# Earlier start for the GpSimd weight-combination loop and a reshuffled residual-split step in the fast gate/up product pipeline

A Trainium2 kernel in raw Bass, reviewed for correctness before it was run.

## The reference

~~~python
import jax, jax.numpy as jnp
from jax import lax
import numpy as np
D_MODEL = 1024
BATCH = 1
SEQ = 512
DEPTH = 1
DEC_BATCH = 8
DEC_SEQ = 8
PAST_LEN = 2048
PAGE_SIZE = 128
HEAD_DIM = 64
D_ATTN = D_MODEL // 2
N_HEADS = D_ATTN // HEAD_DIM
N_KV_HEADS = N_HEADS // 4
GQA_GROUP = N_HEADS // N_KV_HEADS
KV_DIM = N_KV_HEADS * HEAD_DIM
N_BRANCH = 3
CMP_LEN = 32
CMP_STRIDE = 16
CMP_HIDDEN = HEAD_DIM
SEL_BLOCK = 64
N_SEL = 16
WINDOW = 512
ROT_DIM = HEAD_DIM // 4
ROPE_THETA = 500000.0
D_CONV = D_MODEL - D_ATTN
CONV_W = 3
D_MIX = D_ATTN + D_CONV
D_FF = ((8 * D_MODEL + 3 * 256 - 1) // (3 * 256)) * 256
N_IN = D_ATTN + 2 * N_BRANCH * KV_DIM + N_BRANCH * N_HEADS + 3 * D_CONV
Q_BLOCK = 64
EPS = 1e-6
NEG_INF = -1e30
SEL_BONUS = 1e3
kernel_name = 'hymba_nsa_shortconv_adaln_step'
def rmsnorm(x, g):
    xf = x.astype(jnp.float32)
    y = xf * lax.rsqrt(jnp.mean(xf * xf, axis=-1, keepdims=True) + EPS)
    return (y * g.astype(jnp.float32)).astype(x.dtype)
def rope(x, pos):
    half = ROT_DIM // 2
    inv = ROPE_THETA ** (-jnp.arange(half, dtype=jnp.float32) * 2.0 / ROT_DIM)
    ang = pos.astype(jnp.float32)[:, None] * inv[None, :]
    cos = jnp.cos(ang)[:, None, :].astype(x.dtype)
    sin = jnp.sin(ang)[:, None, :].astype(x.dtype)
    x1, x2 = x[..., :half], x[..., half:ROT_DIM]
    return jnp.concatenate([x1 * cos - x2 * sin, x2 * cos + x1 * sin, x[..., ROT_DIM:]], axis=-1)
def masked_softmax(s, mask):
    s = jnp.where(mask, s, NEG_INF)
    m = jnp.max(s, axis=-1, keepdims=True)
    e = jnp.where(mask, jnp.exp(s - m), 0.0)
    return e / jnp.maximum(jnp.sum(e, axis=-1, keepdims=True), 1e-30)
def adaln(c, w_ada, b_ada):
    mod = jax.nn.silu(c) @ w_ada + b_ada
    return jnp.split(mod[:, None, :], 6, axis=-1)
def modulate(x, g, shift, scale):
    return rmsnorm(x, g) * (1.0 + scale) + shift
def project(h, pos, w_in, q_norm_g, k_norm_g):
    b, t, _ = h.shape
    sizes = [D_ATTN] + [KV_DIM] * 6 + [N_BRANCH * N_HEADS] + [D_CONV] * 3
    offs = np.cumsum(sizes)[:-1].tolist()
    q, kc, vc, ks, vs, kw, vw, g, hc, bg, cg = jnp.split(h @ w_in, offs, axis=-1)
    heads = lambda z: z.reshape(b, t, -1, HEAD_DIM)
    q = rope(rmsnorm(heads(q), q_norm_g), pos)
    ks = rope(rmsnorm(heads(ks), k_norm_g[1]), pos)
    kw = rope(rmsnorm(heads(kw), k_norm_g[2]), pos)
    gates = jax.nn.sigmoid(g).reshape(b, t, N_HEADS, N_BRANCH)
    u = cg * hc
    return q, heads(kc), heads(vc), ks, heads(vs), kw, heads(vw), gates, u, bg
def compress(rows, pe, w1, w2):
    b, t = rows.shape[:2]
    r_n = CMP_LEN // CMP_STRIDE
    n_ch = t // CMP_STRIDE
    nc = n_ch - r_n + 1
    chunks = rows[:, :n_ch * CMP_STRIDE].reshape(b, n_ch, CMP_STRIDE, N_KV_HEADS, HEAD_DIM)
    chunks = chunks.transpose(0, 1, 3, 2, 4).reshape(b, n_ch, N_KV_HEADS, CMP_STRIDE * HEAD_DIM)
    proj = jnp.einsum('bnkf,rfh->rbnkh', chunks, w1.reshape(r_n, CMP_STRIDE * HEAD_DIM, CMP_HIDDEN))
    pre = sum(proj[r][:, r:r + nc] for r in range(r_n)) + pe.reshape(-1) @ w1
    out = jax.nn.silu(pre) @ w2
    end = jnp.arange(nc) * CMP_STRIDE + CMP_LEN - 1
    return out, end
def compressed_tokens(kc_raw, vc_raw, k_gain, pe, w_ck1, w_ck2, w_cv1, w_cv2):
    kc, end = compress(kc_raw, pe, w_ck1, w_ck2)
    vc, _ = compress(vc_raw, pe, w_cv1, w_cv2)
    return rope(rmsnorm(kc, k_gain), end), vc, end
def to_blocks(rows):
    b, t = rows.shape[:2]
    ns = -(-t // SEL_BLOCK)
    rows = jnp.pad(rows, ((0, 0), (0, ns * SEL_BLOCK - t), (0, 0), (0, 0)))
    return rows.reshape(b, ns, SEL_BLOCK, N_KV_HEADS, HEAD_DIM).transpose(0, 3, 1, 2, 4)
def nsa_attend(q, q_pos, kc, vc, kc_end, ksb, vsb, kw, vw, kw_pos, gates):
    b, nq = q.shape[:2]
    scale = HEAD_DIM ** -0.5
    qh = q.reshape(b, nq, N_KV_HEADS, GQA_GROUP, HEAD_DIM).transpose(0, 2, 3, 1, 4)
    s = jnp.einsum('bkgqd,bnkd->bkgqn', qh, kc).astype(jnp.float32) * scale
    p_cmp = masked_softmax(s, kc_end[None, :] <= q_pos[:, None])
    o_cmp = jnp.einsum('bkgqn,bnkd->bkgqd', p_cmp.astype(vc.dtype), vc)
    ns = ksb.shape[2]
    blk = jnp.arange(ns)
    c_start = kc_end - (CMP_LEN - 1)
    overlap = ((c_start[:, None] < (blk[None, :] + 1) * SEL_BLOCK)
               & (c_start[:, None] + CMP_LEN > blk[None, :] * SEL_BLOCK)).astype(jnp.float32)
    imp = jnp.einsum('bkgqn,nj->bkqj', p_cmp, overlap)
    cur = (q_pos // SEL_BLOCK)[:, None]
    forced = (blk[None, :] == 0) | (blk[None, :] == cur) | (blk[None, :] == cur - 1)
    causal_blk = blk[None, :] * SEL_BLOCK <= q_pos[:, None]
    score = jnp.where(causal_blk, imp + SEL_BONUS * forced.astype(jnp.float32), NEG_INF)
    n_sel = min(N_SEL, ns)
    _, idx = lax.top_k(score, n_sel)
    take = jax.vmap(jax.vmap(lambda rows, i: rows[i]))
    k_sel = take(ksb, idx).reshape(b, N_KV_HEADS, nq, n_sel * SEL_BLOCK, HEAD_DIM)
    v_sel = take(vsb, idx).reshape(b, N_KV_HEADS, nq, n_sel * SEL_BLOCK, HEAD_DIM)
    pos_sel = (idx[..., None] * SEL_BLOCK + jnp.arange(SEL_BLOCK)).reshape(b, N_KV_HEADS, nq, n_sel * SEL_BLOCK)
    s = jnp.einsum('bkgqd,bkqmd->bkgqm', qh, k_sel).astype(jnp.float32) * scale
    p_slc = masked_softmax(s, (pos_sel <= q_pos[:, None])[:, :, None])
    o_slc = jnp.einsum('bkgqm,bkqmd->bkgqd', p_slc.astype(v_sel.dtype), v_sel)
    s = jnp.einsum('bkgqd,blkd->bkgql', qh, kw).astype(jnp.float32) * scale
    dist = q_pos[:, None] - kw_pos[None, :]
    p_win = masked_softmax(s, (dist >= 0) & (dist < WINDOW) & (kw_pos[None, :] >= 0))
    o_win = jnp.einsum('bkgql,blkd->bkgqd', p_win.astype(vw.dtype), vw)
    o = jnp.stack([o_cmp, o_slc, o_win], axis=-1)
    o = o.transpose(0, 3, 1, 2, 4, 5).reshape(b, nq, N_HEADS, HEAD_DIM, N_BRANCH)
    return jnp.einsum('bqhdc,bqhc->bqhd', o, gates.astype(o.dtype))
def short_conv(u, prev, w_conv):
    ext = jnp.concatenate([prev, u], axis=1)
    t = u.shape[1]
    y = sum(ext[:, k:k + t] * w_conv[k] for k in range(CONV_W))
    return y, ext[:, -(CONV_W - 1):]
def mix_out(o_attn, conv_y, attn_out_g, conv_out_g, w_o):
    b, t = conv_y.shape[:2]
    a = rmsnorm(o_attn.reshape(b, t, D_ATTN), attn_out_g)
    v = rmsnorm(conv_y, conv_out_g)
    return jnp.concatenate([a, v], axis=-1) @ w_o
def swiglu(h, w_gu, w_down):
    g, u = jnp.split(h @ w_gu, 2, axis=-1)
    return (jax.nn.silu(g) * u) @ w_down
def gather_past(pool, page_table, new_rows):
    b = page_table.shape[0]
    old = pool[page_table].reshape(b, -1, N_KV_HEADS, HEAD_DIM)
    return jnp.concatenate([old, new_rows], axis=1)
def setup_inputs(seed: int = 0) -> dict:
    key = jax.random.key(seed)
    k = jax.random.split(key, 32)
    n_pages = PAST_LEN // PAGE_SIZE
    n_pool = (5 * DEC_BATCH * n_pages + 3) // 4
    w_buf = min(WINDOW, PAST_LEN)
    def nrm(kk, shape, s=1.0):
        return jax.random.normal(kk, shape, jnp.float32) * s
    def gain(kk, shape):
        return 1.0 + 0.02 * jax.random.normal(kk, shape, jnp.float32)
    page_table = jax.random.permutation(k[0], n_pool)[:DEC_BATCH * n_pages].reshape(DEC_BATCH, n_pages).astype(jnp.int32)
    pool = (DEPTH, n_pool, PAGE_SIZE, N_KV_HEADS, HEAD_DIM)
    return {
        'x_prompt': nrm(k[1], (BATCH, SEQ, D_MODEL)),
        'x_sample': nrm(k[2], (DEC_BATCH, DEC_SEQ, D_MODEL)),
        'cache_k_cmp': nrm(k[3], pool),
        'cache_v_cmp': nrm(k[4], pool),
        'cache_k_slc': nrm(k[5], pool),
        'cache_v_slc': nrm(k[6], pool),
        'state_k_win': nrm(k[7], (DEPTH, DEC_BATCH, w_buf, N_KV_HEADS, HEAD_DIM)),
        'state_v_win': nrm(k[8], (DEPTH, DEC_BATCH, w_buf, N_KV_HEADS, HEAD_DIM)),
        'state_conv': nrm(k[9], (DEPTH, DEC_BATCH, CONV_W - 1, D_CONV)),
        'page_table': page_table,
        'c_prompt': nrm(k[10], (BATCH, D_MODEL)),
        'c_sample': nrm(k[11], (DEC_BATCH, D_MODEL)),
        'w_ada': nrm(k[12], (DEPTH, D_MODEL, 6 * D_MODEL), 0.5 * D_MODEL ** -0.5),
        'b_ada': nrm(k[13], (DEPTH, 6 * D_MODEL), 0.01),
        'ln1_g': gain(k[14], (DEPTH, D_MODEL)),
        'w_in': nrm(k[15], (DEPTH, D_MODEL, N_IN), D_MODEL ** -0.5),
        'q_norm_g': gain(k[16], (DEPTH, HEAD_DIM)),
        'k_norm_g': gain(k[17], (DEPTH, N_BRANCH, HEAD_DIM)),
        'pe_cmp': nrm(k[18], (DEPTH, CMP_LEN, HEAD_DIM), 0.1),
        'w_ck1': nrm(k[19], (DEPTH, CMP_LEN * HEAD_DIM, CMP_HIDDEN), (CMP_LEN * HEAD_DIM) ** -0.5),
        'w_ck2': nrm(k[20], (DEPTH, CMP_HIDDEN, HEAD_DIM), CMP_HIDDEN ** -0.5),
        'w_cv1': nrm(k[21], (DEPTH, CMP_LEN * HEAD_DIM, CMP_HIDDEN), (CMP_LEN * HEAD_DIM) ** -0.5),
        'w_cv2': nrm(k[22], (DEPTH, CMP_HIDDEN, HEAD_DIM), CMP_HIDDEN ** -0.5),
        'w_conv': nrm(k[23], (DEPTH, CONV_W, D_CONV), CONV_W ** -0.5),
        'attn_out_g': gain(k[24], (DEPTH, D_ATTN)),
        'conv_out_g': gain(k[25], (DEPTH, D_CONV)),
        'w_o': nrm(k[26], (DEPTH, D_MIX, D_MODEL), D_MIX ** -0.5),
        'ln2_g': gain(k[27], (DEPTH, D_MODEL)),
        'w_gu': nrm(k[28], (DEPTH, D_MODEL, 2 * D_FF), D_MODEL ** -0.5),
        'w_down': nrm(k[29], (DEPTH, D_FF, D_MODEL), D_FF ** -0.5),
    }
def reference(x_prompt, x_sample, cache_k_cmp, cache_v_cmp, cache_k_slc, cache_v_slc, state_k_win, state_v_win,
              state_conv, page_table, c_prompt, c_sample, w_ada, b_ada, ln1_g, w_in, q_norm_g, k_norm_g, pe_cmp,
              w_ck1, w_ck2, w_cv1, w_cv2, w_conv, attn_out_g, conv_out_g, w_o, ln2_g, w_gu, w_down):
    bp, tp = x_prompt.shape[:2]
    ts = x_sample.shape[1]
    past = page_table.shape[1] * cache_k_cmp.shape[2]
    wbuf = state_k_win.shape[2]
    pos_p = jnp.arange(tp)
    pos_s = past + jnp.arange(ts)
    xp, xs = x_prompt, x_sample
    per_layer = []
    for l in range(DEPTH):
        sh1, sc1, g1, sh2, sc2, g2 = adaln(c_prompt, w_ada[l], b_ada[l])
        q, kc_r, vc_r, ks, vs, kw, vw, gates, u, bg = project(modulate(xp, ln1_g[l], sh1, sc1), pos_p,
                                                              w_in[l], q_norm_g[l], k_norm_g[l])
        kc, vc, kc_end = compressed_tokens(kc_r, vc_r, k_norm_g[l, 0], pe_cmp[l], w_ck1[l], w_ck2[l], w_cv1[l], w_cv2[l])
        ksb, vsb = to_blocks(ks), to_blocks(vs)
        kwp = jnp.pad(kw, ((0, 0), (WINDOW, 0), (0, 0), (0, 0)))
        vwp = jnp.pad(vw, ((0, 0), (WINDOW, 0), (0, 0), (0, 0)))
        def prompt_block(s0):
            qc = lax.dynamic_slice_in_dim(q, s0, Q_BLOCK, 1)
            gc = lax.dynamic_slice_in_dim(gates, s0, Q_BLOCK, 1)
            kwc = lax.dynamic_slice_in_dim(kwp, s0, WINDOW + Q_BLOCK, 1)
            vwc = lax.dynamic_slice_in_dim(vwp, s0, WINDOW + Q_BLOCK, 1)
            q_pos = s0 + jnp.arange(Q_BLOCK)
            kw_pos = s0 - WINDOW + jnp.arange(WINDOW + Q_BLOCK)
            return nsa_attend(qc, q_pos, kc, vc, kc_end, ksb, vsb, kwc, vwc, kw_pos, gc)
        o = lax.map(prompt_block, jnp.arange(0, tp, Q_BLOCK))
        o = o.transpose(1, 0, 2, 3, 4).reshape(bp, tp, N_HEADS, HEAD_DIM)
        cy, p_conv_l = short_conv(u, jnp.zeros((bp, CONV_W - 1, D_CONV), u.dtype), w_conv[l])
        xp = xp + g1 * mix_out(o, bg * cy, attn_out_g[l], conv_out_g[l], w_o[l])
        xp = xp + g2 * swiglu(modulate(xp, ln2_g[l], sh2, sc2), w_gu[l], w_down[l])
        pw = min(WINDOW, tp)
        prompt_state = (kc_r, vc_r, ks, vs, kw[:, tp - pw:], vw[:, tp - pw:], p_conv_l)
        sh1, sc1, g1, sh2, sc2, g2 = adaln(c_sample, w_ada[l], b_ada[l])
        q, kc_r, vc_r, ks, vs, kw, vw, gates, u, bg = project(modulate(xs, ln1_g[l], sh1, sc1), pos_s,
                                                              w_in[l], q_norm_g[l], k_norm_g[l])
        kc, vc, kc_end = compressed_tokens(gather_past(cache_k_cmp[l], page_table, kc_r),
                                           gather_past(cache_v_cmp[l], page_table, vc_r),
                                           k_norm_g[l, 0], pe_cmp[l], w_ck1[l], w_ck2[l], w_cv1[l], w_cv2[l])
        ksb = to_blocks(gather_past(cache_k_slc[l], page_table, ks))
        vsb = to_blocks(gather_past(cache_v_slc[l], page_table, vs))
        kw_all = jnp.concatenate([state_k_win[l], kw], axis=1)
        vw_all = jnp.concatenate([state_v_win[l], vw], axis=1)
        kw_pos = past - wbuf + jnp.arange(wbuf + ts)
        o = nsa_attend(q, pos_s, kc, vc, kc_end, ksb, vsb, kw_all, vw_all, kw_pos, gates)
        cy, s_conv_l = short_conv(u, state_conv[l], w_conv[l])
        xs = xs + g1 * mix_out(o, bg * cy, attn_out_g[l], conv_out_g[l], w_o[l])
        xs = xs + g2 * swiglu(modulate(xs, ln2_g[l], sh2, sc2), w_gu[l], w_down[l])
        sample_state = (kc_r, vc_r, ks, vs, kw_all[:, ts:], vw_all[:, ts:], s_conv_l)
        per_layer.append(prompt_state + sample_state)
    (p_k_cmp, p_v_cmp, p_k_slc, p_v_slc, p_k_win, p_v_win, p_conv,
     s_k_cmp, s_v_cmp, s_k_slc, s_v_slc, s_k_win, s_v_win, s_conv) = [jnp.stack(z) for z in zip(*per_layer)]
    return (xp, xs, p_k_cmp, p_v_cmp, p_k_slc, p_v_slc, p_k_win, p_v_win, p_conv,
            s_k_cmp, s_v_cmp, s_k_slc, s_v_slc, s_k_win, s_v_win, s_conv)
_drawn_inputs = setup_inputs
def setup_inputs(seed=0):
    import zlib
    import numpy as np
    out = dict(_drawn_inputs(seed))
    spreads = {}
    factors = {'b_ada': 3.031,
     'q_norm_g': 6.967,
     'k_norm_g': 3.054,
     'attn_out_g': 8.0,
     'conv_out_g': 8.0,
     'ln2_g': 8.0}
    for name, (base, spread) in spreads.items():
        noise = np.random.default_rng([zlib.crc32(name.encode()), seed]).standard_normal(out[name].shape)
        drawn = base * np.exp(spread * noise) if base else spread * noise
        out[name] = __import__('jax').numpy.asarray(drawn.astype(out[name].dtype))
    for name, factor in factors.items():
        out[name] = (out[name] * factor).astype(out[name].dtype)
    return out
~~~

## The kernel before

This version passed the check below.

Parts that the change does not touch are left out, as marked.

~~~python
from contextlib import ExitStack
import concourse.bass as bass
import numpy as np
from concourse import mybir
ALU = mybir.AluOpType
ACT = mybir.ActivationFunctionType
AX = mybir.AxisListType.X
F32 = mybir.dt.float32
F32R = mybir.dt.float32r
I32 = mybir.dt.int32
U32 = mybir.dt.uint32
D = 1024
SEQ, NB, NQ = 512, 8, 8
TS = NB * NQ
TOK = SEQ + TS
HALF = TOK // 2
HD, NH, NKV, G = 64, 8, 2, 4
PAST = 2048
CH = PAST // 16
NC = CH - 1
PCH = SEQ // 16
PNC = PCH - 1
NF = 2816
NFT = NF // 128
NC1 = 30
NSEL_FREE = 13
LIFT, TIE = 2.0 ** 64, 1e-30
EPS = 1e-6
NEG = -1e30
QS = HD ** -0.5
WR = 4
CR = 4
TM = [128, 128, 128, 128, TS]
WIDE = TOK + TS
DN_ORDER = (4, 0, 1, 2, 3)
DN_KC = ((0, 1, 2, 3, 4, 5), (4, 3, 2, 1, 0, 5))
KEPT = NFT + 6
TQ, TKC, TVC, TKS, TVS, TKW, TVW, TG, TEND = 0, 512, 640, 768, 896, 1024, 1152, 1280, 1304
C_ID, C_P8, C_ROPE, C_ROPEC, C_CAUS, C_CMB, C_CM01, C_NEW, C_WIN, C_OVL, C_TRI, C_ONE, C_END = np.cumsum(
    [0, 128, 8, 80, 16, 512, 124, 124, 256, 512, 32, 900, 128]).tolist()
ADA_AT = {4: 0, 5: 1, 6: 2, 7: 3, 8: 4, 9: 5, 10: 6, 11: 7}
ADA1_AT = {2: 0, 3: 1, 5: 2, 6: 3, 8: 4, 9: 5, 11: 6, 13: 7}
X_AT = {8: (0, 1), 9: (2, 3), 10: (4,)}
FAST = [(f, m) for f in range(1, 4) for m in (1, 2)] + [(f, m) for f in range(1, 4) for m in (5, 6, 7, 4, 3)]
FAST += [(f, m) for f in range(4, NFT) for m in (1, 2, 5, 6, 7, 4, 3)]
NFAST = len(FAST)
PARTS = [(0, 1), (0, 2), (0, 0), (0, 3)] + FAST
AT = {x: q for q, x in enumerate(PARTS)}
NSLOT = len(PARTS)
MADE = {x: i + 1 for i, x in enumerate([(1, 7)] + [x for x in FAST if x[1] in (4, 5, 6, 7) and x != (1, 7)])}
SEGS = ((2, 0, 96), (3, 96, 224), (4, 224, 288))
SEG_HIGH = [(0, 4), (0, 8), (0, 5), (0, 6), (1, 4), (1, 8), (2, 8), (2, 4), (0, 7), (1, 5), (1, 7), (2, 5), (1, 6), (2, 7), (2, 6),
            (0, 3), (1, 3), (2, 3)]
SEG_LOW = [(0, 4), (0, 5), (0, 8), (1, 4), (1, 8), (2, 8), (2, 4), (1, 5), (2, 5), (0, 7), (1, 7), (2, 7), (0, 6), (1, 6), (2, 6),
           (0, 3), (1, 3), (2, 3)]
ADA_COLS = [(0, 2048), (3 * D, 2048), (2 * D, 1024), (5 * D, 1024)]
HEADS_AT_ONCE = (4, 2, 1, 1)
STEPS = [(t, br, tuple(range(i, i + HEADS_AT_ONCE[t]))) for t in range(4) for br in range(2) for i in range(0, G, HEADS_AT_ONCE[t])]
NST = len(STEPS)
FIRST = [[s for s in range(NST) if STEPS[s][0] == t][0] for t in range(4)] + [NST]
SOFT = [sum(NKV * len(x[2]) for x in STEPS[:s]) for s in range(NST + 1)]
LAG = 3
Q_TURN = {0: 1, 2: 2, 9: 3}
CMP_SCORE = {2: 1, 5: 2, 10: 3}
CMP_EXP = {3: 1, 6: 2, 11: 3}
CMP_NORM = {4: 1, 7: 2, 12: 3}
CMP_TURN = {2: 0, 5: 1, 8: 2, 14: 3}
CMP_VALUE = {3: 0, 6: 1, 9: 2, 16: 3}
OUT_SQUARE = {6: 0, 10: 1, 18: 2}
OUT_SUM = {7: 0, 11: 1, 19: 2}
OUT_COPY = {8: 0, 12: 1, 20: 2}
SAMPLE_HEADS = {2: 0, 3: 1}
CONV_INV, CONV_SCALE, SAMPLE_OUT = {5: 0, 6: 1, 8: 2, 9: 3}, {10: 0, 11: 1, 13: 2, 15: 3}, {9: 0, 11: 1, 13: 2}
SAMPLE_SQUARE, ADA_ROWS, MOD_TURN, MOD_COLS, GATES, ROOT = 15, 14, 17, 18, 17, 22
# ... lines 75 to 108 left out
def plan_banks():
# ... lines 110 to 180 left out
    for t in range(6):
        if t < 5:
            ring.append(("wo", 1, t))
        if 1 <= t < 5:
            ring += [("hT", t - 1, h) for h in range(2)]
    keys = [("gu",) + x for x in FAST]
    keys = [("gp", 0), ("gp", 1)] + keys[:2] + [("gp", 2), ("gp", 3)] + keys[2:]
    last = [(("hT", 4, 0), 5)] + [(key, (6, 7, 2, 3, 4, 0, 1, 5)[i % 8]) for i, key in enumerate(keys)]
# ... lines 189 to 210 left out
def decoder_kernel(nc, a, o):
# ... lines 212 to 214 left out
    with ExitStack() as ctx:
        place = {}
        def sb(name, cols, dt=F32, parts=128):
            place[name] = -(-nc.sbuf_base // 32) * 32
            return ctx.enter_context(nc.sbuf_tensor(name, [parts, cols], dt))
# ... lines 220 to 222 left out
        def sem(name):
            return ctx.enter_context(nc.semaphore(name))
        bank = [ctx.enter_context(nc.psum_tensor(f"bank{i}", [128, 512], F32)) for i in range(8)]
# ... lines 226 to 378 left out
        g_rows = nc.dram_tensor("g_rows", [128, 512], F32).ap()
        x1_rows = nc.dram_tensor("x1_rows", [TOK, D], F32).ap()
        o_rows = nc.dram_tensor("o_rows", [NB, NH, NQ, 192], F32).ap()
# ... lines 382 to 390 left out
        xin_loaded, rows_back, rows_out, stored, kvc_stored = (
            sem(n) for n in ("xin_loaded", "rows_back", "rows_out", "stored", "kvc_stored"))
        x1_out, x1_first_out, x1_back, slot_high, slot_low, made, seg_sum, seg_mid, seg_last, seg_high, seg_low, first_silu, second_silu, t_made, c22_made, gu_done = (
            sem(n) for n in ("x1_out", "x1_first_out", "x1_back", "slot_high", "slot_low", "made", "seg_sum", "seg_mid", "seg_last", "seg_high", "seg_low",
                             "first_silu", "second_silu", "t_made", "c22_made", "gu_done"))
        dve_step, act_step = sem("dve_step"), sem("act_step")
# ... lines 397 to 423 left out
        def loads_of(i):
            key = chunks[i][0]
            if key[0] == "pc":
                return 64
            return 32 if key[0] == "gu" or key[:2] == ("ada", 2) or (key[0] == "wo" and key[2] == 0) else 16
        def weights(pe, key):
            i = chunk_of[key]
# ... lines 431 to 469 left out
        def reads_job(j):
            if j < NFT:
                return lambda eng: want_filled(eng, ("gu",) + FAST[-1])
            n, i, _, _ = down_job(j)
            return (lambda eng: eng.wait_ge(dn_read, 5 * n + i + 1)) if i < 5 else (
# ... lines 475 to 545 left out
        def _(sp):
# ... lines 547 to 549 left out
            def load(i):
                if i >= WR:
# ... lines 552 to 556 left out
                    elif kind == "gu":
                        sp.wait_ge(slot_low, AT[n, 3] + 1)
                        if n:
                            sp.wait_ge(made, MADE[n, 4])
                    elif kind == "dn" and (n, kh) == (0, 0):
                        sp.wait_ge(slot_low, NSLOT + 4)
                    elif kind == "dn":
                        sp.wait_ge(lo_ready, 6 * n + DN_KC[n].index(kh))
                    elif kind == "pc":
                        sp.wait_ge(turned, 17 + n)
# ... lines 567 to 589 left out
                if kind == "gu":
# ... lines 591 to 595 left out
                    return
                if kind == "wo" and kh == 0:
                    for k in range(NKV):
                        sp.dma_start(dst[64 * k:64 * k + 64],
# ... lines 600 to 605 left out
                if kind == "cv":
                    c0 = TEND + 512 * (0, 2, 1)[n]
                if kind == "dn" and kh == 5:
                    nk = NFT - 20
                sp.dma_start(dst[:, 0:nk, 0:w],
# ... lines 611 to 699 left out
            sp.wait_ge(x1_out, 48)
            want_filled(sp, ("gu",) + FAST[-1])
            for t in range(5):
                sp.dma_start(xs[0:TM[t], t, :], x1_rows[128 * t:128 * t + TM[t], :]).then_inc(x1_back, 16)
# ... lines 704 to 713 left out
        def _(pool):
# ... lines 715 to 721 left out
            def window(gp, x):
                if gp and x:
                    want_filled(pool, ("O", gp - 1, 1))
                elif gp:
# ... lines 726 to 735 left out
                                            a[name].rearrange("l n (c i s) k d -> (l n c i) (s k d)", i=4, s=4),
                                            bass.IndirectOffsetOnAxis(idq[:, 8 * n + b:8 * n + b + 1], 0)
                                            ).then_inc(cache_loaded[slot_of(i)], 16)
                if i == 15:
                    constants_load()
            def page(i, name, b):
                pool.indirect_dma_start(cring[:, slot_of(i), :], None,
                                        a[name].rearrange("l n (c s) k d -> (l n c) (s k d)", s=16),
                                        bass.IndirectOffsetOnAxis(idx[:, b:b + 1], 0)
                                        ).then_inc(cache_loaded[slot_of(i)], 16)
            want_emptied(pool, ("chunks",))
            pool.wait_ge(turned, 14)
            want_filled(pool, ("cv", 2, 1, 1))
            def key_pages(gp):
                for b in range(2):
                    if gp:
                        pool.wait_ge(keys_turned, 3 * (gp - 1) + b + 1)
                    page(16 + 4 * gp + b, "cache_k_slc", 2 * gp + b)
                if gp == 0:
                    want_filled(pool, ("cv", 2, 3, 1))
                window(gp, 0)
            def value_pages(gp):
                if gp == 0:
                    pool.wait_ge(turned, 16)
                else:
                    want_filled(pool, ("O", gp - 1, 0))
                for b in range(2):
                    page(18 + 4 * gp + b, "cache_v_slc", 2 * gp + b)
                window(gp, 1)
            key_pages(0)
            value_pages(0)
            key_pages(1)
            for gp in range(1, 4):
                if gp < 3:
                    key_pages(gp + 1)
                value_pages(gp)
            def gates_load(l):
                for y in range(2):
                    at0, cols = (2 * l + y) * 32 * 512, slice(512 * y, 512 * y + 512)
                    pool.dma_start(gbc[:, 0, cols], bass.AP(g_rows.tensor, at0, [[0, 128], [1, 512]])).then_inc(gates_in, 16)
                    pool.dma_start(gbc[0:TS, 1, cols], bass.AP(g_rows.tensor, at0 + 512, [[512, NB], [0, NQ], [1, 512]])
                                   ).then_inc(gates_in, 16)
            want_emptied(pool, ("ada", 2))
            pool.dma_start(g_rows, arows[:, 1024:1536]).then_inc(gates_out, 16)
            for s in range(NST):
                t, br, gs = STEPS[s]
                pool.wait_ge(p_recip, s + 1)
                for k in range(NKV):
                    for j, g in enumerate(gs):
                        c, h, z = column(s, k, j), G * k + g, probs(s, k, j)
                        pool.tensor_scalar(z, z, pinv[:, c:c + 1], gate[:, t, h, 1 + br:2 + br], ALU.mult, ALU.mult).then_inc(p_scaled, 1)
                if s == GATES:
                    want_filled(pool, ("pS", GATES, 0))
                    pool.wait_ge(gates_out, 16)
                    gates_load(0)
            def sums(s):
                seg, a11, a12, a21, a22 = segment(s)
                for h in range(2):
                    want_emptied(pool, ("hT", SEGS[s][0], h))
                pool.tensor_tensor(s_raw[5][:, :, seg], a21, a22, ALU.add).then_inc(seg_sum, 1)
                pool.tensor_tensor(s_raw[7][:, :, seg], a11, a21, ALU.subtract).then_inc(seg_sum, 1)
                pool.wait_ge(seg_sum, 4 * s + 2)
                pool.tensor_tensor(s_raw[6][:, :, seg], a22, s_raw[7][:, :, seg], ALU.subtract).then_inc(seg_sum, 1)
                pool.wait_ge(seg_sum, 4 * s + 3)
                pool.tensor_tensor(a12, a12, s_raw[6][:, :, seg], ALU.subtract).then_inc(seg_sum, 1)
            def make(f, m):
                weights(pool, ("gu", f, 0))
                want_slot(pool, AT[f, m])
                dst = slot(AT[f, m])[0]
                if m == 5:
                    ins = pool.tensor_tensor(dst, block_of(f, 0), block_of(f, 1), ALU.subtract)
                elif m == 6:
                    pool.wait_ge(made, MADE[f, 5])
                    ins = pool.tensor_tensor(dst, block_of(f, 3), slot(AT[f, 5])[0], ALU.subtract)
                elif m == 7:
                    ins = pool.tensor_tensor(dst, block_of(f, 3), block_of(f, 0), ALU.subtract)
                else:
                    pool.wait_ge(made, MADE[f, 6])
                    ins = pool.tensor_tensor(dst, slot(AT[f, 6])[0], block_of(f, 2), ALU.subtract)
                ins.then_inc(made, 1)
            for t in range(3):
                pool.wait_ge(h_high, t + 1)
                c = early_cols(t)
                low(pool, s_lo[2][:, :, c], rawP[:, 4:8, c], s_hi[2][:, :, c]).then_inc(h_low2, 1)
            sums(0)
            pool.wait_ge(seg_low, SEG_LOW.index((2, 3)) + 1)
            for p, (f, m) in enumerate(FAST):
                if m == 6:
                    want_emptied(pool, ("gu", f, 5))
                    want_emptied(pool, ("gu", f, 6))
                    if f > 1:
                        pool.wait_ge(gu_done, 2 * f - 2)
                    pool.tensor_tensor(t_sum, m1s[f % 3], m5s[f % 2], ALU.add).then_inc(t_made, 1)
                if m == 7:
                    want_emptied(pool, ("gu", f, 7))
                    pool.wait_ge(t_made, f)
                    pool.tensor_tensor(m5s[f % 2], u3, m5s[f % 2], ALU.add).then_inc(c22_made, 1)
                if 2 < p < NFAST - 8 and FAST[p + 8][1] >= 4:
                    make(*FAST[p + 8])
        @block.scalar
        def _(act):
            steps = [0]
            def link(ins):
                steps[0] += 1
                ins.then_inc(act_step, 1)
                act.wait_ge(act_step, steps[0])
            act.dma_start(cst[:, 0:C_ROPE], a["consts"][:, 0:C_ROPE]).then_inc(ident_loaded, 16)
            def hidden_load(x):
                w = ("w_ck1", "w_cv1")[x]
                for r in range(2):
                    rows = a[w][0, 1024 * r:1024 * r + 1024, :].rearrange("(i j p) h -> i p j h", i=4, j=8)
                    for i in range(4):
                        act.dma_start(w1v[32 * i:32 * i + 32, x, :, r, :], rows[i]).then_inc((comp_k_loaded, comp_w_loaded)[x], 16)
            hidden_load(0)
            r0 = 0
            for name, n in (("ln1_g", 8), ("ln2_g", 8), ("attn_out_g", 4), ("conv_out_g", 4)):
                dst, src = rowb[r0:r0 + n, :], a[name].rearrange("l (k p) -> (l k) p", p=128)
                if name == "attn_out_g":
                    dst = dst.rearrange("g (k d) -> g k d", k=NKV)
                    src = a[name].rearrange("l (k g d) -> (l g) k d", k=NKV, g=G)
                act.dma_start(dst, src).then_inc(gains_loaded, 16)
                r0 += n
            act.dma_start(rowb[24:36, :], a["w_conv"].rearrange("l w (k p) -> (l w k) p", p=128)).then_inc(gains_loaded, 16)
            for r in range(2):
                act.dma_start(rowb[36 + 8 * r:44 + 8 * r, :].rearrange("j (i p) -> j i p", i=4),
                              bass.AP(a["pe_cmp"].tensor, 1024 * r, [[32, 8], [256, 4], [1, 32]])).then_inc(gains_loaded, 16)
            hidden_load(1)
            for x, w in enumerate(("w_ck2", "w_cv2")):
                act.dma_start(w2[:, 64 * x:64 * x + 64], a[w][0]).then_inc(comp_w_loaded, 16)
            act.dma_start(stc, a["state_conv"].rearrange("l b r f -> (l b r) f")).then_inc(conv_state_loaded, 16)
            act.wait_ge(c_loaded, 32)
            act.activation(scrow, crow, ACT.Silu).then_inc(scrow_ready, 1)
            act.wait_ge(cleared, 1)
            def second_chunks(u):
                n, m = (CH, NC) if u < 16 else (PCH, PNC)
                want_filled(act, ("pre", u))
                if u:
                    act.wait_ge(silu_ready, u)
                act.copy(half[:, :, 0:m], ps(("pre", u))[64:128, 0:2 * n].rearrange("p (k c) -> p k c", k=2)[:, :, 1:n]
                         ).then_inc(half_ready, 1)
            def hidden(u):
                m, x = (NC if u < 16 else PNC), u % 2
                want_emptied(act, ("pre", u))
                if u:
                    want_filled(act, ("cmp", u - 1))
                act.activation(slu[:, :, 0:m], half[:, :, 0:m], ACT.Silu, bias=pebt[:, x:x + 1]).then_inc(silu_ready, 1)
            def first_hidden(k):
                act.wait_ge(h1_mod, min(k + 1, 4))
                high(act.copy, h1hi[k][:, 0:TOK], hT[:, k]).then_inc(h1_hi, 1)
            def high_job1(j):
                if j >= 2:
                    job1_read(act, j - 2)
                for key, raw, hi, lo in job1_parts(j):
                    weights(act, key)
                    ins = high(act.copy, hi, raw)
                ins.then_inc(hi1_ready, 1)
            def nrm(group):
                act.wait_ge(nrm_square, NORM_GROUP[group][-1] + 1)
                c0, c1 = norm_cols(group)
                act.activation(hrt[:, c0:c1], hss[:, c0:c1], ACT.Sqrt, bias=epst[:, 0:1], scale=1.0 / HD
                               ).then_inc(nrm_root, 1)
            def sample_tail(n):
                w = min(512, TEND - 512 * n)
                want_filled(act, ("in", n, 4))
                if n:
                    want_emptied(act, ("in", n - 1, 4))
                act.copy(in_tail[:, 0:w], ps(("in", n, 4))[TS:2 * TS, 0:w]).then_inc(in_tail_ready, 1)
            for u in range(16):
                if 2 <= u <= 6:
                    t = u - 2
                    act.wait_ge(x_loaded[t], 16)
# ... lines 907 to 1018 left out
            for gp in range(4):
# ... lines 1020 to 1031 left out
                for i in range(6):
                    if i == 4 and more:
                        cmp_turned(gp + 1)
                    want_filled(act, ("PT", gp, i))
# ... lines 1036 to 1136 left out
            def sums_high(s, m):
# ... lines 1138 to 1143 left out
                else:
                    act.wait_ge((seg_sum, seg_mid, seg_last)[s], 1 + (5, 7, 6, 3).index(m))
                high(act.copy, s_hi[m][:, :, seg], raw_of(s, m)).then_inc(seg_high, 1)
            def slot_cast(q):
# ... lines 1148 to 1239 left out
            slot_cast(13)
            for p, (f, m) in enumerate(FAST):
                key = ("gu", f, m)
                if p < 6:
# ... lines 1244 to 1271 left out
        def _(dve):
# ... lines 1273 to 1573 left out
            for m in range(4):
                for h in range(2):
                    key = ("cv", 2, m, h)
                    if m == 3 and h:
                        turn_page(0, 1)
                    want_filled(dve, key)
# ... lines 1580 to 1836 left out
            def second_norm(t):
                P = TM[t]
# ... lines 1839 to 1859 left out
            def sums_low(s, m):
                seg = segment(s)[0]
                if m in (7, 6):
                    dve.wait_ge((seg_sum, seg_mid, seg_last)[s], {7: 3, 6: 4}[m])
                dve.wait_ge(seg_high, SEG_HIGH.index((s, m)) + 1)
                low(dve, s_lo[m][:, :, seg], raw_of(s, m), s_hi[m][:, :, seg]).then_inc(seg_low, 1)
            def sum_made(s, m):
                seg, a11, a12, a21, a22 = segment(s)
# ... lines 1868 to 1878 left out
                ins.then_inc(count, 1)
            def slot_rest(q):
                dve.wait_ge(slot_high, q + 1)
                if q < NSLOT and PARTS[q][1] == 5:
                    dve.wait_ge(made, MADE[PARTS[q][0], 6])
                if q < NSLOT and PARTS[q][1] == 6:
                    dve.wait_ge(made, MADE[PARTS[q][0], 4])
                low(dve, slot(q)[2], slot_raw(q), slot(q)[1]).then_inc(slot_low, 1)
# ... lines 1887 to 1902 left out
            for n in range(2):
                cols = slice(512 * n, 512 * n + 512)
                for t in range(6):
                    if n and t == 5:
                        sums_low(0, 8)
                        want_emptied(dve, ("hT", 3, 1))
                        sum_made(1, 5)
                        sum_made(1, 7)
                    if n and t:
                        second_norm(t - 1)
                        if t == 1:
# ... lines 1914 to 1919 left out
                    if t < 5:
# ... lines 1921 to 1923 left out
                        if i:
                            dve.wait_ge(x1_ready, i)
                        if not n and t == 4:
                            dve.wait_ge(wo_tail, 1)
                            frees(dve.tensor_tensor(x1t[0:P, :], ps(key)[0:P, :], otmp[0:P, :], ALU.add), key)
# ... lines 1929 to 1933 left out
                        dve.tensor_tensor(xin[t][0:P, cols], x1t[0:P, :], xin[t][0:P, cols], ALU.add).then_inc(x1_ready, 1)
                    if not n and t == 2:
                        dve.wait_ge(wo_high, 3)
                        for k in range(4):
                            ins = low(dve, last_lo[:, k], last_raw[:, k], last_hi[k])
                        ins.then_inc(wo_low, 1)
                    if n and 1 <= t < 5:
                        first_half(t - 1)
                    if n and t in (2, 3):
                        slot_rest(2 * t - 4)
                        slot_rest(2 * t - 3)
            sums_low(1, 4)
            sum_made(1, 6)
            slot_rest(4)
            slot_rest(5)
            key = ("hT", 4, 0)
            want_filled(dve, key)
            v = rawS.rearrange("p k (b q) -> p k b q", b=8)
            A, B = (mod[:, 1, x, :, 1:9].unsqueeze(3).to_broadcast([128, 8, 8, 8]) for x in range(2))
# ... lines 1953 to 1956 left out
            sums_low(1, 8)
            sums_low(2, 8)
            sums_low(2, 4)
            def plain_product(i, gated, dst):
                want_emptied(dve, ("gp", i - 1))
                want_filled(dve, ("gp", i))
                frees(dve.tensor_tensor(dst, gated, ps(("gp", i))[:, 0:HALF], ALU.mult), ("gp", i))
            def first_made(m):
                weights(dve, ("gu", 1, 0))
                want_slot(dve, AT[1, m])
                dst = slot(AT[1, m])[0]
                if m == 7:
                    ins = dve.tensor_tensor(dst, block_of(1, 3), block_of(1, 0), ALU.subtract)
                elif m == 5:
                    ins = dve.tensor_tensor(dst, block_of(1, 0), block_of(1, 1), ALU.subtract)
                elif m == 6:
                    dve.wait_ge(made, MADE[1, 5])
                    ins = dve.tensor_tensor(dst, block_of(1, 3), slot(AT[1, 5])[0], ALU.subtract)
                else:
                    dve.wait_ge(made, MADE[1, 6])
                    ins = dve.tensor_tensor(dst, slot(AT[1, 6])[0], block_of(1, 2), ALU.subtract)
                ins.then_inc(made, 1)
            plain_product(1, c11s[0], actT[:, 0, 0:HALF])
            sum_made(2, 5)
            first_made(7)
            sums_low(1, 5)
            sum_made(2, 7)
            slot_rest(6)
            slot_rest(7)
            sums_low(2, 5)
            sum_made(2, 6)
            sums_low(0, 7)
            sums_low(1, 7)
            dve.wait_ge(h_low2, 3)
            sum_made(1, 3)
            sum_made(2, 3)
            slot_rest(8)
            slot_rest(9)
            def first_result(f):
                key = ("gu", f, 2)
                want_filled(dve, key)
                want_emptied(dve, ("gu", f, 1))
                if f >= 3:
                    want_done(dve, f - 3)
                frees(dve.tensor_tensor(c11s[f % 3], ps(key)[:, 0:HALF], m1s[f % 3], ALU.add), key)
            sums_low(2, 7)
            sums_low(0, 6)
            first_made(5)
            sums_low(1, 6)
            first_made(6)
            sums_low(2, 6)
            first_made(4)
            first_result(1)
            plain_product(3, c21, actT[:, 0, HALF:TOK])
            slot_rest(10)
            slot_rest(11)
            first_result(2)
            slot_rest(12)
            for s in range(3):
                sums_low(s, 3)
            slot_rest(13)
            for p, (f, m) in enumerate(FAST):
                key = ("gu", f, m)
                if p < 7:
                    continue
                if m == 2:
                    first_result(f)
                if m == 6:
                    want_filled(dve, key)
                    want_emptied(dve, ("gu", f, 2))
                    frees(dve.tensor_tensor(m1s[f % 3], ps(key)[:, 0:HALF], m1s[f % 3], ALU.add), key)
                if m == 7:
                    want_filled(dve, key)
                    want_emptied(dve, ("gu", f, 6))
                    if f > 1:
                        dve.wait_ge(gu_done, 2 * f - 2)
                    frees(dve.tensor_tensor(u3, ps(key)[:, 0:HALF], m1s[f % 3], ALU.add), key)
                if m == 4:
                    want_filled(dve, key)
                    want_emptied(dve, ("gu", f, 7))
                    frees(dve.tensor_tensor(c21, u3, ps(key)[:, 0:HALF], ALU.subtract), key)
                if m == 3:
                    want_filled(dve, key)
                    dve.wait_ge(t_made, f)
                    frees(dve.tensor_tensor(t_sum, ps(key)[:, 0:HALF], t_sum, ALU.add), key)
                if p == 7 or FAST[p - 1][1] != 3:
                    slot_rest(p + 7)
                if p == 8:
                    first_result(3)
                if m == 3:
                    if p + 1 < NFAST:
                        slot_rest(p + 8)
                    want_emptied(dve, key)
                    dve.wait_ge(first_silu, f)
                    if f == 3:
                        dve.wait_ge(x1_first_out, 32)
                        dve.wait_ge(x1_out, 48)
                    dve.tensor_tensor(actT[:, f, 0:HALF], c11s[f % 3], t_sum, ALU.mult).then_inc(gu_done, 1)
                    dve.wait_ge(second_silu, f)
                    dve.wait_ge(c22_made, f)
                    dve.tensor_tensor(actT[:, f, HALF:TOK], c21, m5s[f % 2], ALU.mult).then_inc(gu_done, 1)
                if NFAST - 4 <= p:
                    first_lows(p - NFAST + 4, p - NFAST + 5)
            slot_rest(NSLOT + 3)
            for j in range(NFT + 1, NFT + 7):
                low_job(j)
            dve.wait_ge(gates_back, 64)
            dve.wait_ge(x1_back, 80)
            def down_out(n, i):
                t, cols = DN_ORDER[i], slice(512 * n, 512 * n + 512)
                key, P = ("dn", n, t), TM[t]
                want_filled(dve, key)
                if t == 4:
                    dve.wait_ge(dn_tail_ready, n + 1)
                    frees(dve.tensor_tensor(dn_tail, dn_tail, ps(key)[0:P, :], ALU.add), key)
                    want_emptied(dve, key)
                    link(dve.tensor_tensor(yt[0:P, i % 2, :], dn_tail, gbc[0:P, 1, cols], ALU.mult))
                else:
                    frees(dve.tensor_tensor(yt[0:P, i % 2, :], ps(key)[0:P, :], gbc[0:P, 0, cols], ALU.mult), key)
                    want_emptied(dve, key)
                dve.tensor_tensor(xs[0:P, t, cols], yt[0:P, i % 2, :], xs[0:P, t, cols], ALU.add).then_inc(out_ready, 1)
            for i in range(3):
                down_out(0, i)
            low_job(NFT + 7)
            for i in range(3, 5):
                down_out(0, i)
            for j in range(NFT + 8, NFT + 12):
                low_job(j)
            for i in range(5):
                down_out(1, i)
        @block.tensor
        def _(pe):
            def turn(dst, src):
                P = src.shape[0]
                return pe.transpose(dst, src, ident[0:P, 0:P])
            def products(dst, pairs, first, last):
                for k, ((sh, sl), (mh, ml)) in enumerate(pairs):
                    pe.matmul(dst, sh, ml, start=first and k == 0, stop=False)
                    pe.matmul(dst, sl, mh, start=False, stop=False)
                    ins = pe.matmul(dst, sh, mh, start=False, stop=last and k == len(pairs) - 1)
                return ins
            def products_tail(dst, pairs, first, last):
                for k, (s, (mh, ml)) in enumerate(pairs):
                    pe.matmul(dst, s, ml, start=first and k == 0, stop=False)
                    ins = pe.matmul(dst, s, mh, start=False, stop=last and k == len(pairs) - 1)
                return ins
            pe.wait_ge(ident_loaded, 16)
            def mod_turn(l):
                key = ("mod", l)
                want_free(pe, key)
                want_emptied(pe, ("ada", l))
                for c in range(4):
                    ins = turn(ps(key)[:, 128 * c:128 * c + 128], arows[:, 512 * l + 128 * c:512 * l + 128 * c + 128])
                fills(ins, key)
            def ada_step(g, kk):
                key = ("ada", g)
                if kk == 0:
                    want_free(pe, key)
                w = weights(pe, ("ada", g, kk))
                for j in range(4):
                    ins = pe.matmul(ps(key)[32 * j:32 * j + 32, :], cT[:, 32 * kk:32 * kk + 32], w[:, j, :],
                                    start=kk == 0, stop=kk == 7)
                if kk == 7:
                    fills(ins, key)
                else:
                    ins.then_inc(ada_read, 1)
            def turn_rows():
                pe.wait_ge(scrow_ready, 1)
                want_free(pe, ("cT",))
                for k in range(8):
                    ins = turn(ps(("cT",))[:, 9 * k:9 * k + 9], scrow[:, 128 * k:128 * k + 128])
                fills(ins, ("cT",))
                pe.wait_ge(gains_loaded, 112)
                want_free(pe, ("rows",))
                fills(turn(ps(("rows",))[:, 0:52], rowb[:, :]), ("rows",))
            def position_rows():
                pe.wait_ge(comp_w_loaded, 160)
                want_emptied(pe, ("cT",))
# ... lines 2135 to 2370 left out
            def values(gp):
                for i in range(6):
                    want_emptied(pe, ("PT", gp, i))
                for x in range(2):
                    if gp == 3 and x:
                        prompt_scores(1)
                    key = ("O", gp, x)
# ... lines 2378 to 2489 left out
            for s in range(2, NST + LAG + 1):
# ... lines 2491 to 2525 left out
                if s > LAG:
# ... lines 2527 to 2530 left out
                    for j, g in enumerate(gs):
                        for kk in range(t + 1):
                            for k in range(NKV):
                                c0 = (TVS, TVW)[br] + 64 * k
                                last = pe.matmul(ps(("pO", t))[64 * k:64 * k + 64, 128 * g:128 * g + 128], pj[:, kk, c0:c0 + 64],
                                                 ppT[(2 * v + k) % 4][:, (t + 1) * j + kk, :], start=False,
                                                 stop=v + 1 == FIRST[t + 1] and g == G - 1 and kk == t)
                    if v + 1 == FIRST[t + 1]:
                        fills(last, ("pO", t))
# ... lines 2540 to 2568 left out
            def project_heads(n, t):
# ... lines 2570 to 2573 left out
                w = [(last_hi[k], last_lo[:, k]) if n else (wo_hi[0][:, k], wo_lo[0][:, k]) for k in range(4)]
                if not n and t == 4:
                    fills(products_tail(ps(key)[:, :], [(o_hi[k][:, SEQ:WIDE], w[k]) for k in range(4)], False, True), key)
                    return
# ... lines 2578 to 2601 left out
            def fast_product(p):
                f, m = FAST[p]
                key = ("gu", f, m)
                if f == 1 and m > 2:
                    pe.wait_ge(seg_low, SEG_LOW.index((2, m)) + 1)
                pe.wait_ge(slot_low, AT[f, m] + 1)
                want_free(pe, key)
# ... lines 2609 to 2611 left out
            def plain_step(i):
# ... lines 2613 to 2616 left out
                if i == 2:
                    pe.wait_ge(seg_low, SEG_LOW.index((2, 4)) + 1)
                pe.wait_ge(slot_low, 2 * cols + 2)
                want_free(pe, key)
# ... lines 2621 to 2657 left out
            for j in range(NFT, NFT + 12):
# ... lines 2659 to 2671 left out
                for t in (DN_ORDER, (0, 1, 2, 4, 3), (0, 1, 2, 3))[max(0, i - 3)]:
# ... lines 2673 to 2675 left out
                    if i == 5:
                        fills(ins, ("dn", n, t))
                    if i == 4 and t == 4:
                        pe.wait_ge(lo_ready, j + 1 - NFT)
                        fills(down(n, t, j + 1, range(down_job(j + 1)[3]), False, True), ("dn", n, t))
                if i < 5:
                    ins.then_inc(dn_read, 1)
NORMS = [("kcm", NC, 8, 0, 4, 2, 1), ("kcm", NC, 8, 4, 4, 2, 1)]
# ... lines 2684 to 2686 left out
NORM_COL = [sum(x[2] for x in NORMS[:i]) for i in range(len(NORMS) + 1)]
NORM_GROUP = [range(0, 2), range(2, 11), range(11, 12)]
def norm_cols(group):
    return NORM_COL[NORM_GROUP[group][0]], NORM_COL[NORM_GROUP[group][-1] + 1]
N_STORED = 3 + 1 + 1 + 2 + 8 + 2 + 1 + 8 + 2
_INS = ["x_prompt", "x_sample", "cache_k_cmp", "cache_v_cmp", "cache_k_slc", "cache_v_slc", "state_k_win", "state_v_win",
        "state_conv", "page_table", "c_prompt", "c_sample", "w_ada", "b_ada", "ln1_g", "w_in", "q_norm_g", "k_norm_g",
        "pe_cmp", "w_ck1", "w_ck2", "w_cv1", "w_cv2", "w_conv", "attn_out_g", "conv_out_g", "w_o", "ln2_g", "w_gu", "w_down"]
_OUTS = [("y_prompt", (1, SEQ, D)), ("y_sample", (NB, NQ, D))]
# ... lines 2696 to 2700 left out
def kernel(**inputs):
# ... lines 2702 to 2709 left out
    for name, x in given.items():
        arrays[f"in_{name}"] = x
        ins[name] = nc.dram_tensor(f"in_{name}", x.shape, _mybir.dt.from_np(x.dtype), kind="ExternalInput").ap()
    for name, shape in _OUTS:
        outs[name] = nc.dram_tensor(f"out_{name}", shape, F32, kind="ExternalOutput").ap()
# ... lines 2715 to 2718 left out
~~~

## The change

The change retunes the pipeline that feeds the seven-product gate/up matmuls. GpSimd starts building the combined weight blocks of later column groups once the low parts of segment sums 5, 6 and 7 are split, without waiting for the product-3 operands. VectorE also splits slot 19 two turns earlier, at p = 10 rather than p = 12, so that TensorE finds `slot_low` further ahead. The arithmetic is meant to stay the same.

~~~diff
--- before.py
+++ after.py
@@ -817,9 +817,9 @@
                 pool.wait_ge(h_high, t + 1)
                 c = early_cols(t)
                 low(pool, s_lo[2][:, :, c], rawP[:, 4:8, c], s_hi[2][:, :, c]).then_inc(h_low2, 1)
             sums(0)
-            pool.wait_ge(seg_low, SEG_LOW.index((2, 3)) + 1)
+            pool.wait_ge(seg_low, SEG_LOW.index((2, 6)) + 1)
             for p, (f, m) in enumerate(FAST):
                 if m == 6:
                     want_emptied(pool, ("gu", f, 5))
                     want_emptied(pool, ("gu", f, 6))
@@ -2038,15 +2038,17 @@
                 if m == 3:
                     want_filled(dve, key)
                     dve.wait_ge(t_made, f)
                     frees(dve.tensor_tensor(t_sum, ps(key)[:, 0:HALF], t_sum, ALU.add), key)
-                if p == 7 or FAST[p - 1][1] != 3:
+                if p == 7 or FAST[p - 1][1] != 3 and p != 12:
                     slot_rest(p + 7)
                 if p == 8:
                     first_result(3)
                 if m == 3:
                     if p + 1 < NFAST:
                         slot_rest(p + 8)
+                    if p == 10:
+                        slot_rest(p + 9)
                     want_emptied(dve, key)
                     dve.wait_ge(first_silu, f)
                     if f == 3:
                         dve.wait_ge(x1_first_out, 32)
~~~

## The check

The check is the build for the chip, then a run in the instruction-level simulator with its race detector on. The run must end, and the outputs must be finite and agree with the reference within bounds. The ways it can end:

A. it passes
B. a data race: two accesses to the same memory (SBUF, PSUM or DRAM) that nothing orders, a PSUM bank conflict among them
C. a semaphore race: a wait that different increments can meet, or an increment or clear that is not ordered with a wait and can change what the wait sees
D. deadlock or hang: instructions wait on each other for ever, whether the build finds the cycle, the simulator stops, or the run times out
E. NaN or inf turns up in an output or on the way
F. wrong values: finite, but they differ from the reference by more than the check allows
G. a read of memory that was never written or still holds another tile's data, or an access out of bounds
H. the build refuses the kernel: no space, an operand or instruction that the hardware rules do not allow, or a check of the builder such as low-precision accumulation
I. the chip stops the program with an error

## The review, before the run

**Slot order on VectorE.** Before the loop, `slot_rest` covers 0 to 13.
- Old loop: p=7 does 14, p=8 does 15, p=9 does 16, p=10 does 17 and 18, p=11 none, p=12 does 19, p=13 does 20.
- New loop: p=10 does 17, 18 and 19. At p=12, `FAST[p - 1][1] != 3 and p != 12` is false, and `and` binds before `or`. p=13 still does 20.

Every slot is handled once and in order, so `slot_low` counts still match `AT[f, m] + 1`.

**Can the early `slot_rest(19)` hang?** Slot 19 is `PARTS[19]` = (2,3), so neither `made` wait in `slot_rest` applies. It needs `slot_high` ≥ 20 from ScalarE, whose loop body is not shown. If ScalarE casts about p+8, that is its p=11, product (2,5). TensorE needs `slot_low` ≥ 16 for it, which VectorE p=8 gives. Its bank last held product p=3, emptied by `first_result(2)` before the loop. `m5s[0]` is not yet in use. No cycle appears, but this is not fully closed.

**Memory released by the shorter GpSimd wait.** `SEG_LOW.index((2, 6)) + 1` is 15; the old value was 18. The three remaining steps are (0,3), (1,3) and (2,3), which read the in-place a12. By count 15 all reads of raw sums 5, 6 and 7 are done, and `sum_made(2, 3)` precedes `sums_low(2, 6)` in VectorE order. `t_sum` and `m5s` writes still need `want_emptied` on (1,6) and (1,7), which VectorE reaches after the product-3 lows. Only `make(2,5)`, `make(2,6)`, `make(2,7)` and `make(2,4)`, at p=3 to 6, move earlier.

**The semaphore `made`.** Two engines increment it. `MADE` gives (1,7)=1, (1,5)=2, (1,6)=3, (1,4)=4, (2,5)=5, (2,6)=6. VectorE supplies the first four through `first_made`; GpSimd supplies the rest through `make`. The counts mean anything only if GpSimd's first increment comes after VectorE's fourth.

VectorE's order is `sums_low(0, 6)`, `first_made(5)`, `sums_low(1, 6)`, `first_made(6)`, `sums_low(2, 6)`, `first_made(4)`, `first_result(1)`, and later `sums_low(s, 3)`. The old wait for 18 lay behind `first_made(4)`. The new wait for 15 is met by `sums_low(2, 6)`, one step before it. At that moment `made` is guaranteed only to be 3.

GpSimd then runs p=0 to 2 with no work and reaches `make(2,5)`. For m=5 there is no `made` wait. The other two gates:
- `weights(pool, ("gu", 2, 0))`: this chunk's load appears to depend only on a much earlier ring entry.
- `want_slot(pool, 15)`: `first_made(7)` takes slot 12 before `slot_rest(6)`, so the ring must be at least 7 deep or the old version would have hung. The previous user of slot 15 is then slot 8 or lower. Slot 8 needs only `slot_rest(8)`, which precedes `first_made(4)`.

So `make(2,5)` and `first_made(4)` are unordered, and either can take `made` from 3 to 4.

**Waits that this spoils.**
- `slot_rest(11)`, for (1,6), does `dve.wait_ge(made, MADE[PARTS[q][0], 4])`, which is 4. It protects the raw (1,6) block before its low part is split.
- Reuse of the gu 1 chunk waits `sp.wait_ge(made, MADE[n, 4])` with n=1.
- ScalarE's `slot_cast(13)` must wait for 4 before it reads the (1,4) block.

Each can be met by GpSimd's (2,5) increment while (1,4) is unwritten. `make(2,6)` waits for 5, which needs both increments, so the ambiguity is confined to count 4. Values may come out right under lucky timing, but a detector that checks which increments can satisfy a wait should object. A data race on slot 13 is the secondary form.

**Numerics, shapes and PSUM banks** are unchanged; no operand or tile differs.

The place that deserves the least trust is `pool.wait_ge(seg_low, SEG_LOW.index((2, 6)) + 1)`, because of its unstated role in ordering `made`.

A 10%, B 9%, C 70%, D 6%, E 1%, F 2%, G 1%, H 1%, I 0%

Forecast: C.

## The result

The version failed with a semaphore race.

~~~text
SemaphoreRace: DVE (I-4409) waits for semaphore $155 made >= 4, which can be met by DVE (I-4397) (incremented it to 4) and also by Pool (I-874) (incremented it to 5): on hardware the wait may pass after either.
~~~

## The repair

A later version passed the same check. Against the failing version:

~~~diff
--- before.py
+++ after.py
@@ -812,19 +812,19 @@
                 else:
                     pool.wait_ge(made, MADE[f, 6])
                     ins = pool.tensor_tensor(dst, slot(AT[f, 6])[0], block_of(f, 2), ALU.subtract)
                 ins.then_inc(made, 1)
             for t in range(3):
                 pool.wait_ge(h_high, t + 1)
                 c = early_cols(t)
                 low(pool, s_lo[2][:, :, c], rawP[:, 4:8, c], s_hi[2][:, :, c]).then_inc(h_low2, 1)
             sums(0)
-            pool.wait_ge(seg_low, SEG_LOW.index((2, 6)) + 1)
+            pool.wait_ge(made, MADE[1, 4])
             for p, (f, m) in enumerate(FAST):
                 if m == 6:
                     want_emptied(pool, ("gu", f, 5))
                     want_emptied(pool, ("gu", f, 6))
                     if f > 1:
                         pool.wait_ge(gu_done, 2 * f - 2)
                     pool.tensor_tensor(t_sum, m1s[f % 3], m5s[f % 2], ALU.add).then_inc(t_made, 1)
                 if m == 7:
                     want_emptied(pool, ("gu", f, 7))
~~~

## Why

**The fault.** The semaphore `made` is raised by two engines. `MADE` numbers the products (1,7)=1, (1,5)=2, (1,6)=3, (1,4)=4, (2,5)=5. VectorE supplies the first four through `first_made(7)`, `first_made(5)`, `first_made(6)` and `first_made(4)`. GpSimd supplies the rest through `make`, starting with `make(2, 5)` at its p = 3, where `FAST[p + 8]` is `FAST[11]`. A wait for 4 means "(1,4) is written" only if GpSimd's first increment comes after VectorE's fourth.

Before the change, `pool.wait_ge(seg_low, SEG_LOW.index((2, 3)) + 1)` asked for 18. The 18th increment comes from the last `sums_low(s, 3)`, which stands after `first_made(4)` in VectorE's code. The order of the increments followed from that wait, although the line says nothing about `made`.

The failing line, `pool.wait_ge(seg_low, SEG_LOW.index((2, 6)) + 1)`, asks for 15. The 15th increment comes from `sums_low(2, 6)`, which stands just before `first_made(4)`. By then only the first three increments of `made` are certain. For m = 5, `make` has no wait on `made`, so `make(2, 5)` and `first_made(4)` are unordered.

**The message.** It names a VectorE wait for `made >= 4`, a VectorE increment to 4 and a GpSimd increment to 5. The increment to 4 is `first_made(4)`. The increment to 5 is `make(2, 5)`. The only printed VectorE wait for 4 is in `slot_rest(11)`: slot 11 is (1,6), so it runs `dve.wait_ge(made, MADE[PARTS[q][0], 4])`. In that run the increments came in the intended order, but nothing forced it, so the checker reports that either could meet the wait.

**The repair.** One line changes: `pool.wait_ge(made, MADE[1, 4])`. All of GpSimd's increments of `made` lie in the loop behind it. When GpSimd passes it, the value 4 can only have come from VectorE's four increments. `make(2, 5)` must then bring 5, and later counts come from GpSimd alone, in its own order. This cures the fault: it adds the missing order between the two increments.

Dropping the wait on `seg_low` costs no order that the failing version had. `first_made(4)` stands after `sums_low(2, 6)` on VectorE, so the new wait comes no earlier in VectorE's order. It still releases GpSimd before the `sums_low(s, 3)` steps, so the aim of an earlier start remains.

**What had no part.** The move of `slot_rest(19)` from VectorE's p = 12 to p = 10 is untouched by the repair, and the repaired version passed with it.

**Not settled.** The bodies of `want_slot`, `weights`, `slot` and `slot_cast` are not shown in full. Which gates hold `make(2, 5)` back, and by how much time, is therefore unknown. So is whether other waits for 4 would also have been reported, since only one message is printed.

## On a chip

By the printed code the increments could arrive in the other order on a chip, and a wait for 4 could then pass before (1,4) is written; the tool says that on hardware the wait may pass after either increment. Actual damage is not shown: the reported waiter is on VectorE, several VectorE instructions behind `first_made(4)`, and a ScalarE read of slot 13 would be the likelier victim, but the body of `slot_cast` is left out.

## The review in hindsight

The forecast, C, was right. The deciding step was placing the new threshold in VectorE's order: count 15 is `sums_low(2, 6)`, one step before `first_made(4)`, while `make(2,5)` has no wait on `made`. The tool named the pair of increments and the wait for 4 that the review had listed under `slot_rest(11)`.

Two steps were looser than they read. The review counted SP's `sp.wait_ge(made, MADE[n, 4])` among the waits that could pass "while (1,4) is unwritten". Just above it stands `sp.wait_ge(slot_low, AT[n, 3] + 1)`, which is 15 for n = 1. That count is reached only by `slot_rest(14)`, well behind `first_made(4)` on VectorE, so that reuse was protected in practice. The wait in `slot_rest(11)` likewise follows `first_made(4)` on VectorE itself.

"Slot 8 needs only `slot_rest(8)`" was also stated without `want_slot` in view. What frees a slot is not printed, so it should have been marked as a guess.

## What to carry to other kernels

When a wait is loosened, list every semaphore that the waiting engine raises afterwards, not only the memory that the wait guards. If two engines raise one semaphore to numbered counts, find the line that puts the first engine's last increment before the second engine's first. A wait on a different semaphore may be the only thing supplying that order; waiting on the shared count itself at the hand-over, as the repair does, states it directly, provided that none of the second engine's increments come before that wait.
